# A change to a kernel

A Trainium2 kernel in raw Bass. Each change is traced through the code before it is run; then its result is given, and at the end why.

## The inputs

From the reference program:

~~~python
D_MODEL = 1024
BATCH = 1
SEQ = 512
DEPTH = 2
N_A_LAYERS = DEPTH // 2
N_B_LAYERS = DEPTH - N_A_LAYERS
LRU_WIDTH = D_MODEL * 3 // 2
LRU_BLOCKS = 16
LRU_BLOCK_W = LRU_WIDTH // LRU_BLOCKS
CONV_WIDTH = 4
LRU_C = 8.0
N_Q_HEADS = 16
N_KV_HEADS = 2
GROUP = N_Q_HEADS // N_KV_HEADS
HEAD_DIM = 64
ATT_WIDTH = N_Q_HEADS * HEAD_DIM
WINDOW = 128
BLOCK = 128
EPS = 1e-6
DEPTH_2 = 1
H_NSA = 4
H_DIL = 6
H_SB = 6
DIL_PAIRS = ((128, 1), (512, 4), (2048, 16))
N_DIL_GROUPS = len(DIL_PAIRS)
H_PER_DIL = H_DIL // N_DIL_GROUPS
CMP_LEN = 32
CMP_STRIDE = 16
CMP_HIDDEN = 128
SEL_BLOCK = 64
SEL_TOPK = 16
WIN_NSA = 512
Q_BLOCK = 128
D_FF = 4 * D_MODEL
N_SOFTMAX_HEADS = H_NSA + H_DIL
RMS_EPS = 1e-6
NEG_INF = -1e30
FORCE_BONUS = 1e4
NSA_Q_W = H_NSA * HEAD_DIM
NSA_KV_W = 6 * HEAD_DIM
NSA_GATE_W = 3 * H_NSA
DIL_W = 3 * H_DIL * HEAD_DIM
SB_W = 3 * H_SB * HEAD_DIM
D_PROJ = NSA_Q_W + NSA_KV_W + NSA_GATE_W + DIL_W + SB_W
D_CAT = (H_NSA + H_PER_DIL + H_SB) * HEAD_DIM
def setup_inputs(seed=0):
    out = dict(first_inputs(seed))
    for name, value in second_inputs(seed + 1).items():
        if name != "x":
            out[name + "_2"] = value
    return out
def setup_inputs(seed=0):
    import zlib
    import numpy as np
    out = dict(_drawn_inputs(seed))
    spreads = {}
    factors = {'a_norm_g': 4.885,
     'a_gate_r_b': 8.0,
     'a_gate_i_b': 8.0,
     'kv_norm_g': 8.0,
     'k_norm_g': 8.0,
     'b_norm_g': 8.0,
     'q_norm_g': 8.0,
     'sinks': 27.627,
     'norm_mix_2': 18.774,
     'norm_mlp_2': 27.88,
     'qk_gain_nsa_2': 40.587,
     'qk_gain_dil_2': 53.004,
     'cmp_pe_2': 24.816}
    for name, (base, spread) in spreads.items():
        noise = np.random.default_rng([zlib.crc32(name.encode()), seed]).standard_normal(out[name].shape)
        drawn = base * np.exp(spread * noise) if base else spread * noise
        out[name] = jnp.asarray(drawn.astype(out[name].dtype))
    for name, factor in factors.items():
        out[name] = (out[name] * factor).astype(out[name].dtype)
    return out
~~~

## The kernel

This version passes the check below. Parts that the changes do not touch are left out, as marked.

~~~python
from contextlib import ExitStack
import numpy as np
import concourse.bass as bass
from concourse import mybir
F32 = mybir.dt.float32
F32R = mybir.dt.float32r
ALU = mybir.AluOpType
ACT = mybir.ActivationFunctionType
AX = mybir.AxisListType
P = 128
D = 1024
S = 512
# ... lines 13 to 20 left out
UNIT = 1024
RING = 4
# ... lines 23 to 42 left out
U_G2 = U_G1 + 4
U_G3 = U_G2 + 4
U_OUT2 = U_G3 + 4
U_MLP = U_OUT2 + 8
MLP_CHUNKS = 4
UNITS = U_MLP + 16 * MLP_CHUNKS
U_POOL = U_GB
# ... lines 50 to 55 left out
def source_unit(u):
# ... lines 57 to 65 left out
    for first, count, at in ((U_G1, 4, 4), (U_F0, 1, 8), (U_G2, 4, 9), (U_F1, 1, 17), (U_F4, 1, 18), (U_G4, 4, 19), (U_F2, 2, 23),
                             (U_G3, 4, 25), (U_F3, 2, 29)):
# ... lines 68 to 82 left out
                  ("q", 1), ("k", 1), ("nsa", 4), ("dil", 2), ("sinks", 16), ("pe", 32), ("w2", 2 * HD)]:
    PC[_name] = _at
    _at += _n
NPAR = _at
A_P = 0
A_QRAW, A_SQH = 0, 2048
A_VS, A_KT, A_SG = 4096, 8192, 9728
A_OT, A_BIAS, A_TAB = 14208, 15232, 16512
A_SWA = A_BIAS + 768
A_HID, A_KCR, A_KCD = A_BIAS + 1024, A_BIAS + 1088, A_BIAS + 1152
A_RG = A_OT
A_END = A_TAB + 2048
A_PT1, A_PT2 = 1024, 5504
A_R0, A_R1, A_R2, A_SQG, A_CT, A_RAW = 0, 2048, 3584, 5120, 6656, 7168
A_CT1 = 5120
A_LT = 7552
A_ST = A_BIAS + 512
A_QRAW1 = A_SG + 2048
A_TANH = 2560
A_YT = (3584, A_BIAS + 256)
A_VD, A_VST, A_VN = 8576, 10112, 11648
A_OT2, A_VC4, A_HIDT, A_BIAS4, A_BIASD = 12160, 14208, 14464, 14720, 14720
T_D0, T_D1, T_D2, T_DC, T_STK, T_CMP = 0, 256, 768, 1280, 1792, 1920
NTAB = 2048
ITEMS1 = {-3: ("gate", 4, 8), 14: ("gate", 5, 6), 30: ("gate", 6, 6), 46: ("gate", 7, 6)}
TURNS2 = dict(zip((28, 30, 31, 33, 34, 36, 37, 39, 40, 42, 43, 45),
                  [("q", 0), ("q", 2), ("q", 4), ("k", 0), ("k", 2), ("k", 4), ("q", 1), ("q", 3), ("q", 5), ("k", 1), ("k", 5), ("k", 3)]))
LATE = "nnDnDnnDnDnnDnDnnDnDnnnn"
PIECE_STEPS = {"G1": (0, 1, 2, 3, 4, 5, 6, 7), "G2": (9, 12, 13, 14, 15, 16, 17, 18), "G3": (20, 23, 24, 25, 26, 27, 28, 29)}
PIECES = {step: (name, q // 2, q % 2) for name, steps in PIECE_STEPS.items() for q, step in enumerate(steps)}
# ... lines 113 to 118 stand in the diff
TAILS = {1: {-1: ((0, 0, 6),), 0: ((1, 0, 6), (0, 6, 7), (1, 6, 7)), 1: ((2, 0, 4),), TURN_LAG - 1: ((2, 4, 7), (3, 0, 4))},
         2: {-1: ((0, 0, 4),), 0: ((1, 0, 4),), 1: ((2, 0, 1),), TURN_LAG - 1: ((2, 1, 5), (0, 4, 5), (1, 4, 5))}}
BEGUN = {a: {m: max(end for parts in steps.values() for n, _, end in parts if n == m)
             for m in {n for parts in steps.values() for n, _, _ in parts}} for a, steps in TAILS.items()}
EVAC = {"gate": "D"}
SCORE_BANKS = {1: (0, 1, 2), 2: (0, 1, 2, 7)}
F_UNIT = {0: U_F0, 1: U_F1, 4: U_F4, 2: U_F2, 5: U_F5, 3: U_F3, 6: U_F6}
F_ORDER = (1, 4, 2, 5, 3, 6)
MIX_TILE = {0: 10, 1: 7, 2: 8, 3: 6, 4: 9, 5: 0}
MIX_ORDER = (3, 4, 0, 5, 2, 1)
Q_TILE, KS_TILE, KW_TILE = 2, 4, 5
SLOT2 = {"stick": 0, "nsa": 2, "dil": 2}
def plan():
    seg1 = [("wout", m, "X") for m in range(8)] + [("kv", t, "A") for t in range(4)] + [("ssq", 1, "N")]
    seg1 += [("gate", 0, "D"), ("gate", 1, "D"), ("rstd", 1, "B")] + [("q0", t, "A") for t in range(4)]
    seg1 += [("kT", j, "D") for j in range(2)] + [("q1", t, "A") for t in range(4)]
    seg1 += [("qT", j, "D") for j in range(4)] + [("gate", j, "D") for j in (2, 3)]
    seg1 += [("qT", j, "D") for j in range(4, 8)]
    seg2 = [("bout", m, "X") for m in range(8)] + [("G0", t, "A") for t in range(4)] + [("ssq", 2, "N")]
    seg2 += [("F", 0, "D"), ("rstd", 2, "B"), ("F", 1, "D")] + [("G4", t, "A") for t in range(4)]
    seg2 += [("hid", 0, "A"), ("hid", 1, "A"), ("F", 4, "D")] + [("nT", j, "D") for j in range(6)]
    seg2 += [("hT", 0, "A"), ("F", 2, "D"), ("kc", 0, "A"), ("F", 5, "D"), ("F", 3, "D"), ("kcT", 0, "A"), ("F", 6, "D")]
    pieces = [(name, t) for name in PIECE_STEPS for t in range(TB)]
    seg2 += [(name, t, "A") for name, t in pieces]
    at2 = {key: 7 for key in [("F", 6)] + pieces}
    bank, free, before = {}, {}, {}
    count = {"A": 0, "D": 0}
    for seg, items in ((seg1, ITEMS1), (seg2, {})):
        for i, (name, j, who) in enumerate(seg):
            key = (name, j)
# ... lines 149 to 152 left out
            elif who == "X":
# ... lines 154 to 156 left out
            earlier = [k for k in (item[:2] for item in seg[:i]) if bank[k] == bank[key]]
            before[key] = free[earlier[-1]] if earlier else None
        for key in (item[:2] for item in items.values()):
# ... lines 160 to 162 left out
    last = {bank[item[:2]]: free[item[:2]] for item in seg2}
    return bank, free, before, last
def attention_one():
    batches = [dict(kind="swa", head=h, pair=h // 2, half=h % 2, last=h % 2 == 1) for h in range(16)]
    groups = [dict(b=h, n=n, w=[128 if n == 0 else 256]) for h in range(16) for n in range(TB)]
    return batches, groups
def attention_two():
    def stick(p):
        return [dict(kind="stick", head=2 * p + h, pair=3 + p, half=h, last=h == 1) for h in range(2)]
    def nsa(p):
        return [dict(kind=kind, head=2 * p + h, x=x, pair=p, half=h, last=h == 1 and x == 2)
                for h in range(2) for x, kind in ((1, "sel"), (2, "win"))]
    cmp_ = [dict(kind="cmp", first=n, pair=None, half=0, last=False) for n in (0, 2)]
    dil = [dict(kind="dil", head=h, pair=2, half=h, last=h == 1) for h in range(2)]
# ... lines 177 to 212 left out
        for key in (extra or {}).get(i, ()):
# ... lines 214 to 216 left out
        for key in extra[i]:
# ... lines 218 to 220 left out
def two_block_kernel(nc, x_d, weights_d, params_d, tables_d, swa_d, ident_d, out_d):
    BANK, FREE, BEFORE, LAST_USE = plan()
    ctx = ExitStack()
    with ctx:
# ... lines 225 to 229 left out
        raw = sb("raw", [P, RING, UNIT])
        wh = sb("wh", [P, RING, UNIT], F32R)
        wl = sb("wl", [P, RING, UNIT], F32R)
# ... lines 233 to 244 left out
        hold = sb("hold", [P, 2])
# ... lines 246 to 285 left out
        held = sem("unit_held")
        high_done = sem("high_done")
        split_done = sem("split_done")
        units_done = sem("units_done")
# ... lines 290 to 346 left out
        done[("wout", 7)] = (units_done, U_KV)
        for t in range(4):
            done[("kv", t)] = (units_done, U_GA)
            done[("q0", t)] = (units_done, U_Q1)
            done[("q1", t)] = (units_done, U_GB)
            done[("G0", t)] = (units_done, U_F0)
            done[("G4", t)] = (units_done, U_G4 + 4)
            for n, (name, u) in enumerate((("G1", U_G1), ("G2", U_G2), ("G3", U_G3))):
                done[(name, t)] = (piece_done, 3 * n + t + 1) if t < TB - 1 else (units_done, u + 4)
        for j in range(8):
            u = U_GA + j if j < 2 else U_GB + j - 2
            done[("gate", j)] = (units_done, u + 1)
            done[("bout", j)] = (units_done, U_BOUT + j + 1)
            done[("out2", j)] = (units_done, U_OUT2 + j + 1)
        for j in range(7):
            done[("F", j)] = (units_done, F_UNIT[j] + 1)
        done[("hid", 0)] = done[("hid", 1)] = (units_done, U_F2)
        for key in ([("ssq", 1), ("rstd", 1), ("kT", 0), ("kT", 1)] + [("qT", j) for j in range(8)]
                    + [("ssq", 2), ("rstd", 2)] + [("nT", j) for j in range(6)] + [("hT", 0), ("kc", 0), ("kcT", 0)]
                    + [("ssq", 3), ("rstd", 3)]):
# ... lines 367 to 373 left out
        def _(sp_):
            def load(j, ahead, u):
                if ahead is not None:
                    sp_.wait_ge(split_done, ahead)
                sp_.dma_start(raw[:, j, :], weights_d[u].rearrange("a p n -> (a p) n")).then_inc(loaded[j], 16)
# ... lines 379 to 391 left out
            moved = (U_G0 // RING * RING, -(-U_OUT2 // RING) * RING)
# ... lines 393 to 438 left out
        def make_attention(a):
# ... lines 440 to 475 left out
            pairs = sorted(end_of[b] for b, batch in enumerate(batches) if batch["last"])
# ... lines 477 to 573 left out
            def pe_part(pe, item, tail, behind_scores=None):
                def scores(i):
# ... lines 576 to 584 left out
                    for k, w in enumerate(g["w"]):
# ... lines 586 to 588 left out
                        elif a == 2:
# ... lines 590 to 616 left out
                def values(i):
# ... lines 618 to 620 left out
                    if i == start_of[b]:
                        if ahead_in_bank(b) is not None:
                            pe.wait_ge(*fin_of(ahead_in_bank(b)))
                        elif a == 2:
# ... lines 625 to 637 left out
                def pair_turn(p):
                    for b, batch in enumerate(batches):
                        if batch["pair"] == pair_of[p] and (batch["last"] or batch["kind"] == "dil"):
# ... lines 641 to 655 left out
                for i in range(-LOOK - 1, ng + OUT_LAG):
# ... lines 657 to 674 left out
                    if i in part_at:
# ... lines 676 to 678 left out
                        item(key, range(KD * q // parts, KD * (q + 1) // parts))
                    if a == 2 and i in PIECES:
                        item(*PIECES[i])
                    for m, k0, k1 in TAILS[a].get(i - ng, ()):
                        if k0 > 0:
                            pass
                        elif m < 3:
# ... lines 686 to 689 left out
            def act_part(act, item, behind_scores=None):
# ... lines 691 to 740 left out
                    pr = probs_of(i)[:, 0:g["w"][0]]
                    act.activation(pr, pr, ACT.Exp).then_inc(s["sprobs"], 1)
                def copy_out(i):
                    for c, blocks in groups[i]["chunks"]:
                        if c % 2 == 1 or a == 1:
                            pt_copy(act, c, blocks, lambda o, i_: act.activation(o, i_, ACT.Copy))
                for i in range(-LOOK, ng + OUT_LAG):
                    if 0 <= i + LOOK < ng:
                        soft1(i + LOOK)
                    if a == 2 and i in TAKEN:
                        item(TAKEN[i])
                    if a == 2 and i == F6_HIGH:
                        act.wait_ge(s["scores"], groups[7]["strip0"] + 1)
                        item(("F", "high"))
                    if a == 2 and i == SCALES_AT:
                        item(("scales", 0))
                    if a == 2 and i - 1 in TURNS2:
                        name, m = TURNS2[i - 1]
                        act.wait_ge(*chunk_ready(chunk_of[name, m]))
                        src = B[3 + chunk_of[name, m] % 2][:]
                        scale = hsc[:, 2:3] if name == "q" else par[:, PC["dil"] + 1:PC["dil"] + 2]
                        if DIL_ORDER.index(TURNS2[i - 1]) == 0:
                            act.wait_ge(units_done, U_G3 + 4)
                        act.activation(dil_tile(name, m, 0), src, ACT.Copy, scale=scale)
                        act.activation(doubles[DIL_ORDER.index(TURNS2[i - 1]) % 2].rearrange("p t q -> p (t q)"), src, ACT.Copy,
                                       scale=scale).then_inc(chunk_taken(chunk_of[name, m])[0], 1)
                    if 0 <= i + LOOK - 1 < ng:
                        masked(i + LOOK - 1)
                    if i == -1 and a == 2:
                        behind_scores()
                    if 0 <= i < ng:
# ... lines 772 to 777 stand in the diff
                        if p >= 2:
                            act.wait_ge(s["pair_done"], p - 1)
                        act.activation(th[:, p % 2, :], sg[:, p, :], ACT.Tanh).then_inc(tanh_done, 1)
            last_of_chunk = {c: i for i, g in enumerate(groups) for c, _ in g["chunks"]}
            def pt_copy(eng, c, blocks, copy):
                eng.wait_ge(s["pt_ready"], c + 1)
                earlier = [k for k in range(c - slots, -1, -slots) if k in last_of_chunk]
                if earlier:
                    eng.wait_ge(s["o_done"], last_of_chunk[earlier[0]] + 1)
                n = len(blocks) * P
                copy(pt[:, c % slots, 0:n], B[3 + c % 2][:, 0:n]).then_inc(s[("pt_even", "pt_odd")[c % 2]], 1)
            def dve_part(dve, link, item):
                def bias_part(kind, k):
                    if kind == "dil":
                        return (ar(A_TAB + T_STK, 256), ar(A_R1, 512), ar(A_VC4, 512))[k]
                    return bias[:, 0:256 if kind == "swa" else 512]
                def make_bias(b):
                    kind = b["kind"]
                    if kind == "cmp":
                        for h in range(4):
                            last = dve.tensor_scalar(bias4[:, :, h, :], ar(A_TAB + T_CMP, TB, 32), -slope10(6 + h), None, ALU.mult)
                        link(last)
                        return
                    h = b["head"]
                    if kind == "swa":
                        parts = [(A_SWA - A_TAB, 256, float(np.exp2(np.float32(-8.0 * (h + 1) / 16))))]
                    elif kind in ("sel", "win"):
                        parts = [(T_DC, 512, slope10(6 + h))]
                    else:
                        parts = [(T_D0, 256, slope10(h)), (T_D1, 512, slope10(2 + h)), (T_D2, 512, slope10(4 + h))]
                    for k, (t, w, slope) in enumerate(parts):
                        last = dve.tensor_scalar(bias_part(kind, k), ar(A_TAB + t, w), -slope, None, ALU.mult)
                    link(last)
                def mask1(i):
# ... lines 812 to 823 left out
                    if kind == "cmp":
                        st = g["strip0"]
                        dve.wait_ge(s["scores"], st + 1)
                        for h in range(4):
                            e = dve.tensor_tensor_reduce(pr[:, 32 * h:32 * h + 32], score_bank(st)[:, 32 * h:32 * h + 32],
                                                         bias4[:, n, h, :], -1.0, 1e29, ALU.add, ALU.min, negc[:, n, h:h + 1])
# ... lines 830 to 832 left out
                    for k, w in enumerate(g["w"]):
# ... lines 834 to 843 left out
                        elif kind == "swa":
# ... lines 845 to 847 left out
                        dve.tensor_tensor_reduce(pr[:, 0:w], z, bb, -1.0, init, ALU.add, ALU.min, out_m)\
                           .then_inc(strip_read(st)[0], 1)
                        dve.wait_ge(*strip_read(st))
                def mask2(i):
# ... lines 852 to 859 left out
                    link(dve.tensor_tensor_scan(lt[:, ::-1], pr[:, ::-1], lt[:, ::-1], 0.0, ALU.add, ALU.add))
                    dve.tensor_tensor(pr, z, lt, ALU.subtract).then_inc(strip_read(g["strip0"])[0], 1)
# ... lines 862 to 865 left out
                def divisors(bi):
# ... lines 867 to 878 left out
                    if kind == "dil":
                        link(dve.tensor_reduce(den[:], rsum[:, ring_of[bi], :, :], AX.X, ALU.add))
# ... lines 881 to 884 left out
                def finish(bi):
# ... lines 886 to 908 left out
                    if kind == "swa":
                        dve.wait_ge(s["esum"], bi + 1)
                        dve.wait_ge(s["o_done"], ended)
                        link(dve.tensor_tensor(den[:].unsqueeze(2), ov[:, :, HD:HD + 1], esink[:, bi % 2, :].unsqueeze(2),
                                               ALU.add))
# ... lines 914 to 919 left out
                    if kind in ("sel", "win"):
                        for n in range(TB):
                            e = dve.scalar_tensor_tensor(out=dst[:, n, :], in0=o[:, n, :], scalar=den[:, n:n + 1], in1=dst[:, n, :],
                                                         op0=ALU.mult, op1=ALU.add)
# ... lines 924 to 927 left out
                def pair_out(p):
                    dve.wait_ge(*pair_turned(p))
                    to = batches[groups[pairs[p]]["b"]]["pair"]
                    if a == 1:
# ... lines 932 to 935 left out
                        link(dve.scalar_tensor_tensor(out=yt, in0=th[:, p % 2, :], scalar=1.0, in1=sg[:, p, :],
                                                      op0=ALU.add, op1=ALU.mult))
                        dve.tensor_tensor(yt, B[7][:], yt, ALU.mult).then_inc(s["pair_done"], 1)
                    else:
# ... lines 940 to 943 left out
                        dve.tensor_tensor(yl[:, to, :], src, yh[:, to, :], ALU.subtract).then_inc(chunk_taken(c)[0], 1)
                for i in range(-LOOK, ng + OUT_LAG):
# ... lines 946 to 951 left out
                    if a == 2 and i in (-1, F6_LOW):
                        item(("F", "scale" if i < 0 else "low"))
# ... lines 954 to 959 left out
                    if a == 2 and i in TAKEN:
                        item(TAKEN[i])
                    if a == 1 and 0 <= i - FIN_LAG < ng and i - FIN_LAG == end_of[groups[i - FIN_LAG]["b"]]:
                        finish(groups[i - FIN_LAG]["b"])
                    if a == 1 and i in evac_at:
                        item(evac_at[i])
                    if a == 1 and i - OUT_LAG in pairs:
                        pair_out(pairs.index(i - OUT_LAG))
            def pool_part(pool):
                def dilated_scales():
# ... lines 970 to 977 left out
                    pool.tensor_scalar(v, v, 1.0 / HD, EPS, ALU.mult, ALU.add).then_inc(scale_ask, 1)
# ... lines 979 to 983 left out
                    pool.tensor_scalar(y, y, -0.5, 1.5, ALU.mult, ALU.add).then_inc(scale_step, 1)
# ... lines 985 to 1003 left out
                                       raw_[:, :, m * HD:(m + 1) * HD].unsqueeze(2).to_broadcast([P, TB, 2, HD]),
                                       rq.unsqueeze(3).to_broadcast([P, TB, 2, HD]), ALU.mult).then_inc(dil_doubled, 1)
                def split_dil(k):
                    name, m = DIL_ORDER[k]
                    src = doubles[k % 2].rearrange("p t q -> p (t q)")
                    pool.wait_ge(*chunk_taken(chunk_of[name, m]))
                    pool.wait_ge(dil_doubled, min(k + 2, len(DIL_ORDER)))
                    rows = slice(HD, P) if name == "q" else slice(0, P)
                    pool.tensor_tensor(dil_tile(name, m, name == "k")[rows, :], src[rows, :], dil_tile(name, m, 0)[rows, :],
                                       ALU.subtract).then_inc(dil_split, 1)
                for k in range(len(DIL_ORDER) + 1):
                    if k < len(DIL_ORDER):
                        double(k)
                    if k > 0:
                        split_dil(k - 1)
            return pe_part, act_part, dve_part, len(pairs), lambda p: chunk_taken(chunk_of["pair", p]), pool_part
        def slope10(i):
            return float(np.exp2(np.float32(-8.0) * np.float32(i + 1) / np.float32(10)))
        nsink = sb("nsink", [P, 16])
        ATT1, ATT2 = make_attention(1), make_attention(2)
        @block.gpsimd
        def _(pool):
            pool.memset(hold[:], 0.0).then_inc(held, 1)
            pool.wait_ge(held, 1)
            def split(u, j, lap, first):
                pool.wait_ge(loaded[j], 16 * lap + 16)
                if not first:
                    pool.wait_ge(units_done, u - RING + 1)
                pool.tensor_tensor(hold[:], hold[:], hold[:], ALU.add).then_inc(held, 1)
                pool.tensor_scalar(wh[:, j, :], raw[:, j, :], 1.0, 1.0, ALU.mult, ALU.mult).then_inc(high_done, 1)
                pool.wait_ge(high_done, u + 1)
# ... lines 1035 to 1040 stand in the diff
                    split(u, u % RING, u // RING, u < RING)
                    u += 1
                if (end - u) // RING > 0:
                    with pool.Fori(u // RING, end // RING) as lap:
                        for j in range(RING):
                            split(RING * lap + j, j, lap, False)
                for u in range(max(u, end // RING * RING), end):
                    split(u, u % RING, u // RING, False)
            def split_pair(p):
                yt = ar(A_YT[p % 2], 512)
                pool.wait_ge(att[1]["pair_done"], p + 1)
                pool.tensor_scalar(yh[:, p, :], yt, 1.0, 1.0, ALU.mult, ALU.mult).then_inc(pair_high, 1)
                pool.wait_ge(pair_high, p + 1)
                pool.tensor_tensor(yl[:, p, :], yt, yh[:, p, :], ALU.subtract).then_inc(y_ready, 1)
            assert U_GB + 6 == U_BOUT and len(ITEMS1) == 4
            done_pairs = 0
            last = U_POOL
            pool.wait_ge(split_done, U_POOL)
            for n, step in enumerate(sorted(ITEMS1)):
                while 8 * done_pairs + 7 + TURN_LAG < step:
                    split_pair(done_pairs)
                    done_pairs += 1
                split_units(last, U_BOUT + n + 1)
# ... lines 1064 to 1070 stand in the diff
        def _(pe):
            def three(out, lh, ll, rh, rl, start, stop):
                pe.matmul(out, lh, rh, start=start, stop=False)
                pe.matmul(out, lh, rl, start=False, stop=False)
                return pe.matmul(out, ll, rh, start=False, stop=stop)
            def tile(w, j, k):
                return w[:, j, k * P:(k + 1) * P]
            def feature_major(u, j, out, ah, al, n=KD, ready=None, ks=None, rows=None):
                pe.wait_ge(split_done, u + 1)
                for k in ks or range(n):
                    if ready:
                        pe.wait_ge(ready[0], ready[1] + ready[2] * k)
                    r, y = rows[k] if rows else (k, k)
                    mm = three(out, tile(wh, j, r), tile(wl, j, r), ah[:, y, :], al[:, y, :], k == 0, k == n - 1)
                if k == n - 1:
                    mm.then_inc(units_done, 1)
            def free(key):
                if BEFORE[key]:
                    who, value = BEFORE[key]
                    pe.wait_ge(FREESEM[who], value)
            def token_major(u0, units, width, name, ah, al, ready=None, only=None):
                per = KD // units
                for u in only or range(u0, u0 + units):
                    pe.wait_ge(split_done, u + 1)
                    for kk in range(per):
                        k = (u - u0) * per + kk
                        if ready:
                            pe.wait_ge(ready[0], ready[1] + ready[2] * k)
                        cols = slice(kk * (UNIT // per), kk * (UNIT // per) + width)
                        for t in range(TB):
# ... lines 1101 to 1103 left out
                            mm = three(B[BANK[(name, t)]][:, 0:width], ah[:, k, ts], al[:, k, ts],
                                       wh[:, u % RING, cols], wl[:, u % RING, cols], k == 0, k == KD - 1)
                    mm.then_inc(units_done, 1)
# ... lines 1107 to 1142 left out
            def gate_products(g):
                for r in range(2):
                    u = ri_unit(g, r)
                    pe.wait_ge(split_done, u + 1)
                    for n, (ki, o) in enumerate(GATE_TILES):
# ... lines 1148 to 1153 left out
                        mm = three(B[t % 8][:], tile(wh, u % RING, n), tile(wl, u % RING, n), yh[:, XC[g] + ki, :],
                                   yl[:, XC[g] + ki, :], first, n == 6 or GATE_TILES[n + 1][1] != o)
                    mm.then_inc(units_done, 1)
# ... lines 1157 to 1172 left out
            for k in range(9):
                u = U_WOUT + k
                pe.wait_ge(split_done, u + 1)
                pe.wait_ge(y_ready, k // 3 + 1)
                for m in range(KD):
                    if k == 0 and m >= 2:
                        pe.wait_ge(sig_done, 6 * NG - 6 + m - 1)
                    mm = three(B[m][:], tile(wh, u % RING, m), tile(wl, u % RING, m), yh[:, k, :], yl[:, k, :], k == 0, False)
                mm.then_inc(units_done, 1)
            pe.wait_ge(split_done, U_WOUT + 12)
            pe.wait_ge(y_ready, NG)
            for m in range(KD):
                for k in range(9, 12):
                    u = U_WOUT + k
                    mm = three(B[m][:], tile(wh, u % RING, m), tile(wl, u % RING, m), yh[:, k, :], yl[:, k, :], False, k == 11)
                    if m == KD - 1:
                        mm.then_inc(units_done, 1)
# ... lines 1190 to 1223 left out
            def output_tile(a, m, ks):
                u, n = ((U_BOUT, KD), (U_OUT2, 6))[a - 1]
# ... lines 1226 to 1240 left out
            def f_tile(j, ks=None):
                u = done[("F", j)][1] - 1
                if ks is None or ks[0] == 0:
                    free(("F", j))
                feature_major(u, u % RING, B[BANK[("F", j)]][:], xh, xl, ks=ks)
# ... lines 1246 to 1254 left out
            for q, u in enumerate(U_W1):
                if q == 2:
                    f_tile(4)
                pe.wait_ge(split_done, u + 1)
                for l8 in range(8):
                    l = q * 8 + l8
                    for c in range(2):
                        rows = slice(HD * c, HD * c + HD)
                        cols = slice(l8 * P, (l8 + 1) * P)
                        mm = three(B[BANK[("hid", c)]][0:32, 0:P], ch[rows, l, :], cl[rows, l, :],
                                   wh[rows, u % RING, cols], wl[rows, u % RING, cols], l == 0, l == 31)
                mm.then_inc(units_done, 1)
# ... lines 1267 to 1296 left out
            def piece(name, t, half):
                u0, width = {"G1": (U_G1, 396), "G2": (U_G2, 384), "G3": (U_G3, 384)}[name]
# ... lines 1299 to 1301 left out
                for u in (u0 + 2 * half, u0 + 2 * half + 1):
                    pe.wait_ge(split_done, u + 1)
                    for kk in range(2):
                        k = 2 * (u - u0) + kk
                        cols = slice(512 * kk, 512 * kk + width)
                        mm = three(B[BANK[name, t]][:, 0:width], xh[:, k, ts], xl[:, k, ts], wh[:, u % RING, cols],
                                   wl[:, u % RING, cols], k == 0, k == KD - 1)
                    if t == TB - 1:
                        mm.then_inc(units_done, 1)
# ... lines 1311 to 1325 left out
            def mlp_chunk(c, first, later):
                if first:
                    first_two()
                for i in range(2 if first else 0, KD):
                    if later:
                        pe.wait_ge(up_read, KD * c + i - 3)
                    elif i >= 6:
                        pe.wait_ge(up_read, i - 5)
                    elif i < 4:
# ... lines 1335 to 1341 left out
                for m in range(KD):
                    if later or m >= 4:
                        pe.wait_ge(down_read, KD * c + m - 3)
                    elif m < 2:
# ... lines 1346 to 1354 left out
        def _(act):
# ... lines 1356 to 1369 left out
            def high_half(u):
                act.wait_ge(loaded[u % RING], 16 * (u // RING) + 16)
                if u >= RING:
                    act.wait_ge(units_done, u - RING + 1)
                act.activation(wh[:, u % RING, :], raw[:, u % RING, :], ACT.Copy).then_inc(high_done, 1)
            act.preload_act_table_set("exp_and_others")
            act.wait_ge(in_par, 16)
            high_half(0)
            for k in range(KD):
                high_and_square(0, k, (in_x[k // 2], 16))
                if k == 3:
                    high_half(1)
            high_half(2)
            act.wait_ge(lam_ask, 1)
            act.activation(sp[:, 1, :], sp[:, 1, :], ACT.Exp).then_inc(lam_done, 1)
            high_half(3)
# ... lines 1386 to 1390 left out
            def sigmoid(g, r):
                if r == 0 and 0 < g < NG - 1:
                    act.wait_ge(y_ready, g)
                act.wait_ge(units_done, ri_unit(g, r) + 1)
# ... lines 1395 to 1412 left out
            high_half(4)
            high_half(5)
            conv_high(0, 0)
            high_half(6)
            conv_high(0, 1)
            conv_high(0, 2)
            high_half(7)
            high_half(8)
            for g in range(1, NG):
                b = xb_unit(g, 0)
                high_half(b + 3)
                high_half(b + 4)
                conv_high(g, 0)
                high_half(b + 5)
                conv_high(g, 1)
                high_half(b + 6)
                sigmoid(g - 1, 0)
                conv_high(g, 2)
                high_half(b + 7)
                sigmoid(g - 1, 1)
                high_half(b + 8)
                decay(g - 1)
                high_half(b + 9)
                variance_root(g - 1)
                high_half(b + 10)
            high_half(U_WOUT + 1)
            high_half(U_WOUT + 2)
            sigmoid(NG - 1, 0)
            high_half(U_WOUT + 3)
            sigmoid(NG - 1, 1)
            decay(NG - 1)
            high_half(U_WOUT + 4)
            variance_root(NG - 1)
            for u in range(U_WOUT + 5, U_KV + 1):
                high_half(u)
            for m in range(KD):
                act.wait_ge(x_new, m + 1)
                act.activation(yh[:, m, :], x[:, m, :], ACT.Copy, scale=gain("g_kv", m)).then_inc(xh_ready, 1)
                if m == KD - 1:
                    high_half(U_KV + 1)
                act.activation(ar(A_P, KD, S)[:, m, :], x[:, m, :], ACT.Square).then_inc(sq_ready, 1)
            high_half(U_GA)
            for m in range(KD):
                act.activation(xh[:, m, :], x[:, m, :], ACT.Copy, scale=gain("g_b", m)).then_inc(xh_ready, 1)
            high_half(U_GA + 1)
            root()
            high_half(U_Q0)
            high_half(U_Q0 + 1)
# ... lines 1461 to 1472 left out
            high_half(U_Q0 + 2)
            root(P, TB * 2)
            high_half(U_Q0 + 3)
            take_rstd(1, B[BANK[("rstd", 1)]])
            for u in range(U_Q1, U_Q1 + 4):
                high_half(u)
# ... lines 1479 to 1520 left out
            def stick_high(f):
                p, key = (f - 1) % 3, f >= 4
                st = ar(A_ST, 512)
                act.wait_ge(evac_d, FREE[("F", f)][1])
# ... lines 1525 to 1530 left out
                    wait_done(act, (name, t))
                    act.activation(dst[:, t, :], B[BANK[(name, t)]][:, 0:384], ACT.Copy, scale=rx[:, t:t + 1]).then_inc(evac_a, 1)
            stick_high(1)
            take_values("G4", vst)
            for c in range(2):
                wait_done(act, ("hid", c))
                act.activation(hidt[0:31, c, :], B[BANK[("hid", c)]][0:31, 0:P], ACT.Gelu_apprx_tanh).then_inc(evac_a, 1)
            stick_high(4)
            for j in range(6):
                wait_done(act, ("nT", j))
                act.activation(q_stack(j) if j < 4 else side((KS_TILE, KW_TILE)[j - 4], 0), B[BANK[("nT", j)]][:], ACT.Copy,
                               scale=hsc[:, 1:2] if j < 4 else gain("nsa", j - 2)).then_inc(turned_high, 1)
            wait_done(act, ("hT", 0))
            bk = B[BANK[("hT", 0)]]
            act.activation(hid[:, 0, 0:31], bk[:, 0:31], ACT.Copy)
            act.activation(hid4[:, :, 0:31], bk[:, 32:63].unsqueeze(1).to_broadcast([P, 4, 31]), ACT.Copy).then_inc(evac_a, 1)
            wait_done(act, ("kc", 0))
            bk = B[BANK[("kc", 0)]]
            act.activation(kcr[0:31, :], bk[0:31, 0:HD], ACT.Copy)
            act.activation(ar(A_SQG, HD)[0:31, :], bk[0:31, 0:HD], ACT.Square, accum_out=skc[0:31, :])
            for h in range(4):
                rows = slice(32 * h, 32 * h + 32)
                e = act.activation(vc4[rows, h, :], bk[rows, HD:2 * HD], ACT.Copy)
            e.then_inc(evac_a, 1)
            stick_high(2)
            root(31, 1)
            act.preload_act_table_set("natural_log_exp_and_others")
            stick_high(5)
            stick_high(3)
            wait_done(act, ("kcT", 0))
# ... lines 1561 to 1567 stand in the diff
                    act.activation(v4[:, 1, 0:TB * 12], v4[:, 0, 0:TB * 12], ACT.Ln).then_inc(root_log, 1)
                    act.wait_ge(root_log, 1)
                    act.activation(v4[:, 1, 0:TB * 12], v4[:, 1, 0:TB * 12], ACT.Exp, scale=-0.5).then_inc(scale_root, 1)
                elif name == "G3":
                    take_values("G3", vd, (t,))
                else:
                    wait_done(act, key)
                    bk = B[BANK[key]]
                    act.activation({"G1": r1, "G2": r2}[name][:, t, :], bk[:, 0:384], ACT.Copy)
                    if name == "G1":
                        act.activation(gates[:, t, :], bk[:, 384:396], ACT.Copy, scale=rx[:, t:t + 1]).then_inc(gates_raw, 1)
                    act.wait_ge(heads_summed, 3 + t + TB * (name == "G2"))
                    act.activation(ar(A_CT1, 384), bk[:, 0:384], ACT.Square).then_inc(evac_a, 1)
                    if key == ("G1", TB - 1):
                        act.wait_ge(gates_raw, TB)
                        act.activation(gates[:], gates[:], ACT.Exp, scale=-1.0).then_inc(gates_exp, 1)
            ATT2[1](act, later, lambda: None)
            for m in range(KD):
                high_and_square(3, m, (x_new, 2 * KD + m + 1))
            root()
            up = ar(A_P + 4096, 2, 512)
            sq2 = ar(A_P + 5120, 2, 512)
            def mlp_chunk(c, first):
                for i in range(KD):
                    if first and i == 0:
                        take_rstd(3, B[5])
                    act.wait_ge(up_read, KD * c + i + 1)
                    if not first or i >= 2:
                        act.wait_ge(ff_ready, KD * c + i - 1)
                    act.activation(sq2[:, i % 2, :], up[:, i % 2, :], ACT.Square)
# ... lines 1598 to 1602 left out
        def _(dve):
# ... lines 1604 to 1611 left out
            def rsqrt(rows, cols, y):
# ... lines 1613 to 1618 left out
                link(dve.tensor_scalar(t, t, -0.5, 1.5, ALU.mult, ALU.add))
                return dve.tensor_tensor(y, r, t, ALU.mult)
            def low_part(k, dh, dl, name, high_count):
                dve.wait_ge(xh_ready, high_count)
                dve.scalar_tensor_tensor(out=dl[:, k, :], in0=x[:, k, :], scalar=gain(name, k), in1=dh[:, k, :],
                                         op0=ALU.mult, op1=ALU.subtract).then_inc(xl_ready, 1)
            def add_square(q, k):
                if k > 0:
                    sq = ar(A_P, KD, S)
                    dve.wait_ge(sq_ready, KD * q + k + 1)
                    dve.tensor_tensor(sq[:, 0, :], sq[:, 0, :], sq[:, k, :], ALU.add).then_inc(sq_added, 1)
                    dve.wait_ge(sq_added, (KD - 1) * q + k)
            def token_norm(q, bank):
                wait_done(dve, ("ssq", q))
                dve.tensor_scalar(v4[:, 0, 0:TB], bank[:, 0:TB], 1.0 / D, EPS, ALU.mult, ALU.add).then_inc(ssq_read, 1)
# ... lines 1634 to 1644 left out
            def low_half(u):
                dve.wait_ge(high_done, u + 1)
                dve.tensor_tensor(wl[:, u % RING, :], raw[:, u % RING, :], wh[:, u % RING, :], ALU.subtract)\
                   .then_inc(split_done, 1)
            low_half(0)
            for k in range(0, KD, 2):
# ... lines 1651 to 1653 left out
                if k == 2:
                    low_half(1)
                add_square(0, k)
                add_square(0, k + 1)
            low_half(2)
# ... lines 1659 to 1663 left out
            link(dve.tensor_scalar(s2, s1, 2.0, None, ALU.add))
# ... lines 1665 to 1668 left out
            for c in (15, 13, 11, 9, 7, 5, 3):
                link(dve.scalar_tensor_tensor(out=s3, in0=s3, scalar=1.0 / c, in1=s2, op0=ALU.add, op1=ALU.mult))
            link(dve.scalar_tensor_tensor(out=s3, in0=s3, scalar=1.0, in1=s1, op0=ALU.add, op1=ALU.mult))
            link(dve.tensor_scalar(s0, lam, -1.0, 0.0, ALU.mult, ALU.max))
            link(dve.scalar_tensor_tensor(out=s0, in0=s3, scalar=2.0, in1=s0, op0=ALU.mult, op1=ALU.add))
            link(dve.tensor_scalar(lam, s0, -8.0, None, ALU.mult))
            link(dve.tensor_scalar(nlam, s0, 8.0, None, ALU.mult))
            low_half(3)
# ... lines 1677 to 1683 left out
            def conv(g, i):
                t, xc = 3 * g + i, xcs[g % 2]
                dve.wait_ge(units_done, xb_unit(g, i) + 1)
                dve.tensor_tensor(ub[:, i, 3:515], B[rg_tile(g, "xb", i) % 8][:], rstd[:], ALU.mult).then_inc(xb_evac, 1)
                dve.wait_ge(xb_evac, t + 1)
                link(dve.tensor_scalar(xc[:, i, :], ub[:, i, 0:512], channel(g, i, 0), channel(g, i, 4), ALU.mult, ALU.add))
                for j in range(1, 4):
                    e = dve.scalar_tensor_tensor(out=xc[:, i, :], in0=ub[:, i, j:j + 512], scalar=channel(g, i, j),
                                                 in1=xc[:, i, :], op0=ALU.mult, op1=ALU.add)
# ... lines 1693 to 1695 left out
            def conv_low(g, i):
                dve.wait_ge(xc_high, 3 * g + i + 1)
                dve.tensor_tensor(yl[:, XC[g] + i, :], xcs[g % 2][:, i, :], yh[:, XC[g] + i, :], ALU.subtract).then_inc(xc_ready, 1)
            def gate_out(g, i):
                dve.wait_ge(units_done, gate_unit(g, i) + 1)
# ... lines 1701 to 1704 left out
            def variance(g):
                dve.wait_ge(decay_sq, g + 1)
                dve.scalar_tensor_tensor(out=th3[:], in0=rr[:], scalar=1.0, in1=th3[:], op0=ALU.add, op1=ALU.mult)\
                   .then_inc(var_ready, 1)
            def recurrence(g):
                dve.wait_ge(var_root, g + 1)
                link(dve.tensor_tensor(rg_i[g][:], rg_i[g][:], th3[:], ALU.mult))
                for i in range(3):
                    e = dve.tensor_tensor_scan(rr[:, i, :], aa[:, i, :], rg_i[g][:, i, :], 0.0, ALU.mult, ALU.add)
                link(e)
            def gated_output(g):
                link(dve.tensor_tensor(rr[:], rr[:], gts[g % 2][:], ALU.mult))
                if g == 2:
                    dve.wait_ge(units_done, ri_unit(NG - 1, 1) + 1)
                dve.tensor_scalar(yh[:, 3 * g:3 * g + 3, :], rr[:], 1.0, None, ALU.mult).then_inc(rg_high, 1)
            def output_low(g):
                dve.wait_ge(rg_high, g + 1)
                dve.tensor_tensor(yl[:, 3 * g:3 * g + 3, :], rr[:], yh[:, 3 * g:3 * g + 3, :], ALU.subtract).then_inc(y_ready, 1)
            dve.wait_ge(rstd_ready, 1)
            low_half(4)
            conv(0, 0)
            low_half(5)
            conv(0, 1)
            conv_low(0, 0)
            low_half(6)
# ... lines 1730 to 1732 left out
            low_half(7)
            conv_low(0, 2)
            gate_out(0, 1)
            low_half(8)
            for g in range(1, NG):
                b = xb_unit(g, 0)
                gate_out(g - 1, 2)
                low_half(b + 3)
                if g > 1:
                    recurrence(g - 2)
                low_half(b + 4)
# ... lines 1744 to 1750 left out
                low_half(b + 5)
                conv_low(g, 1)
                conv(g, 2)
                low_half(b + 6)
                conv_low(g, 2)
                low_half(b + 7)
                gated_input(g - 1)
                low_half(b + 8)
                gate_out(g, 0)
                variance(g - 1)
                low_half(b + 9)
                gate_out(g, 1)
                low_half(b + 10)
            gate_out(NG - 1, 2)
            low_half(U_WOUT + 1)
            recurrence(NG - 2)
            low_half(U_WOUT + 2)
            gated_output(NG - 2)
            output_low(NG - 2)
            low_half(U_WOUT + 3)
            gated_input(NG - 1)
            low_half(U_WOUT + 4)
            variance(NG - 1)
            low_half(U_WOUT + 5)
            recurrence(NG - 1)
            low_half(U_WOUT + 6)
            gated_output(NG - 1)
            output_low(NG - 1)
            for u in range(U_WOUT + 7, U_KV + 1):
                low_half(u)
            dve.wait_ge(y_ready, NG)
            for m in range(KD):
                wait_done(dve, ("wout", m))
                dve.tensor_tensor(x[:, m, :], B[m][:], x[:, m, :], ALU.add).then_inc(x_new, 1)
# ... lines 1785 to 1788 left out
            low_half(U_KV + 1)
            for m in range(KD):
                add_square(1, m)
            low_half(U_GA)
            for m in range(KD):
                low_part(m, xh, xl, "g_b", 2 * KD + m + 1)
            low_half(U_GA + 1)
            token_norm(1, B[BANK[("ssq", 1)]])
            low_half(U_Q0)
            low_half(U_Q0 + 1)
            def head_scales(n):
# ... lines 1800 to 1802 left out
                link(dve.tensor_scalar(v4[:, 0, 0:TB * n], v4[:, 0, 0:TB * n], 1.0 / HD, EPS, ALU.mult, ALU.add))
# ... lines 1804 to 1816 left out
            link(dve.tensor_reduce(head_view(0, 2), sqk[:].rearrange("p t (h d) -> p t h d", d=HD), AX.X, ALU.add))
# ... lines 1818 to 1829 left out
            low_half(U_Q0 + 2)
            low_half(U_Q0 + 3)
# ... lines 1832 to 1834 left out
            for u in range(U_Q1, U_Q1 + 4):
                low_half(u)
            sqh = ar(A_SQH, TB, 512)
            def norm_queries(half):
                qr = ar((A_QRAW, A_QRAW1)[half], TB, 512)
                dve.wait_ge(evac_a, FREE[(f"q{half}", TB - 1)][1])
                dve.tensor_reduce(head_view(0, 8), sqh[:].rearrange("p t (h d) -> p t h d", d=HD), AX.X, ALU.add)\
# ... lines 1842 to 1849 left out
            def low_part_of(key, count, dst, high, rows, scale):
                dve.wait_ge(heads_high, count)
                return dve.scalar_tensor_tensor(out=dst[rows, :], in0=B[BANK[key]][rows, :], scalar=scale[rows, :],
                                                in1=high[rows, :], op0=ALU.mult, op1=ALU.subtract)
# ... lines 1854 to 1869 left out
            for m in range(KD):
                wait_done(dve, ("bout", m))
                dve.tensor_tensor(x[:, m, :], B[m][:], x[:, m, :], ALU.add).then_inc(x_new, 1)
# ... lines 1873 to 1878 left out
            def sum_heads(name, count):
                dve.wait_ge(evac_a, FREE[(name, TB - 1)][1])
                dve.tensor_reduce(head_view(0, 6), sqg[:].rearrange("p t (h d) -> p t h d", d=HD), AX.X, ALU.add)\
# ... lines 1882 to 1886 left out
            wait_done(dve, ("F", 0))
            dve.tensor_tensor(ct, B[BANK[("F", 0)]][:], rstd[:], ALU.mult).then_inc(evac_d, 1)
            dve.wait_ge(evac_d, FREE[("F", 0)][1])
# ... lines 1890 to 1894 left out
            for half in range(2):
                e = dve.tensor_tensor(rawc[:, 16 * half:16 * half + 16, 0:31], cv[:, :, half:half + 31],
                                      pe_[:, 16 * half:16 * half + 16].unsqueeze(2).to_broadcast([P, 16, 31]), ALU.add)
# ... lines 1898 to 1900 left out
            dve.tensor_tensor(yl[:, 0:2, :], rc, yh[:, 0:2, :], ALU.subtract).then_inc(cmp_ready, 1)
# ... lines 1902 to 1909 left out
            def scale_f(j):
                wait_done(dve, ("F", j))
                if F_ORDER.index(j):
                    dve.wait_ge(heads_split, F_ORDER.index(j))
                dve.scalar_tensor_tensor(out=st, in0=B[BANK[("F", j)]][:], scalar=HD ** -0.5 if j < 4 else 1.0,
                                         in1=rstd[:], op0=ALU.mult, op1=ALU.mult).then_inc(evac_d, 1)
            def low_f(j):
                dve.wait_ge(pair_halves, F_ORDER.index(j) + 1)
                p = (j - 1) % 3
                if j < 4:
                    e = dve.tensor_tensor(stick_side(p, 0, 1), st, stick_side(p, 0, 0), ALU.subtract)
                else:
                    for which in (1, 2):
                        e = dve.scalar_tensor_tensor(out=stick_side(p, which, 1), in0=st, scalar=sides[:, which - 1:which],
                                                     in1=stick_side(p, which, 0), op0=ALU.mult, op1=ALU.subtract)
                e.then_inc(heads_split, 1)
            link(dve.tensor_reduce(sides[:], ident[:].rearrange("p (c d) -> p c d", c=2), AX.X, ALU.add))
# ... lines 1927 to 1930 left out
            for j in range(6):
                dve.wait_ge(turned_high, j + 1)
                rows = slice(HD, P) if j < 4 else slice(0, P)
                high = q_stack(j) if j < 4 else side((KS_TILE, KW_TILE)[j - 4], 0)
                low = high if j < 4 else side((KS_TILE, KW_TILE)[j - 4], 1)
                scale = hsc[:, 1:2] if j < 4 else gain("nsa", j - 2)
                dve.scalar_tensor_tensor(out=low[rows, :], in0=B[BANK[("nT", j)]][rows, :], scalar=scale[rows, :],
                                         in1=high[rows, :], op0=ALU.mult, op1=ALU.subtract).then_inc(evac_d, 1)
# ... lines 1939 to 1943 left out
            link(dve.tensor_scalar(v4[0:31, 0, 0:1], skc[0:31, :], 1.0 / HD, EPS, ALU.mult, ALU.add))
# ... lines 1945 to 1951 left out
            def item(key):
                name, j = key
                if name == "F":
                    (scale_f if j == "scale" else low_f)(6)
                elif name in ("G1", "G2"):
                    dve.wait_ge(evac_a, FREE[key][1])
                    at = 6 * (name == "G2")
                    dve.tensor_reduce(head_view(0, 12)[:, j, at:at + 6], ar(A_CT1, 384).rearrange("p (h d) -> p h d", d=HD), AX.X,
                                      ALU.add).then_inc(heads_summed, 1)
                    if key == ("G1", TB - 1):
                        dve.wait_ge(gates_exp, 1)
                        link(dve.tensor_scalar(gates[:], gates[:], 1.0, 1e35, ALU.add, ALU.min))
            ATT2[2](dve, link, item)
            for m in range(KD + 1):
                if m < KD:
                    wait_done(dve, ("out2", m))
                    dve.tensor_tensor(x[:, m, :], B[m][:], x[:, m, :], ALU.add).then_inc(x_new, 1)
# ... lines 1969 to 1976 left out
            def mlp_chunk(c, first):
                def relu(i):
                    dve.wait_ge(units_done, U_MLP + 16 * c + i + 1)
# ... lines 1980 to 1983 left out
                def low(i):
                    dve.wait_ge(up_sq, KD * c + i + 1)
                    dve.tensor_tensor(yl[:, i, :], sq2[:, i % 2, :], yh[:, i, :], ALU.subtract).then_inc(ff_ready, 1)
# ... lines 1987 to 1989 left out
                for m in range(KD):
                    dve.wait_ge(units_done, U_MLP + 16 * c + 8 + m + 1)
                    dve.tensor_tensor(x[:, m, :], B[4 + m % 4][:], x[:, m, :], ALU.add).then_inc(down_read, 1)
# ... lines 1993 to 2084 left out
~~~

## The check

Each version is built for the chip and then run in the instruction-level simulator with its race detector on. The run must end, and the outputs must be finite and agree with the reference within bounds. A version can fail by a data race, a semaphore race, a deadlock, NaN or inf, wrong values, a read of memory that it has not written, or a refusal by the build. The simulator fills memory that was never written with NaN and refuses most reads of bytes that still belong to an earlier tile.

## Change 1, to the kernel above

~~~diff
--- before.py
+++ after.py
@@ -113,6 +113,7 @@
 TAKEN = {PIECE_STEPS[name][2 * t + 1] + 1: (name, t) for name in PIECE_STEPS for t in range(TB)}
 GATES_AT = PIECE_STEPS["G1"][-1] + 1
 SCALES_AT = PIECE_STEPS["G2"][-1] + 6
+HIGHS_AT = {PIECE_STEPS[before][6 + n] + 1: (u + 2 * n, u + 2 * n + 1) for before, u in (("G1", U_G2), ("G2", U_G3)) for n in range(2)}
 WIDE_FROM = 36
 F6_HIGH, F6_LOW = 5, 6
 TURN_LAG, OUT_LAG = 5, 6
@@ -772,6 +773,9 @@
                         copy_out(i)
                     if 0 <= i + LOOK - 1 < ng:
                         soft2(i + LOOK - 1)
+                    if a == 2 and i in HIGHS_AT:
+                        for u in HIGHS_AT[i]:
+                            item(("high", u))
                     if a == 1 and i in pairs:
                         p = pairs.index(i)
                         act.wait_ge(evac_d, FREE[("gate", p)][1])
@@ -1035,6 +1039,13 @@
                 pool.tensor_tensor(wl[:, j, 0:512], raw[:, j, 0:512], wh[:, j, 0:512], ALU.subtract)
                 pool.tensor_tensor(wl[:, j, 512:1024], raw[:, j, 512:1024], wh[:, j, 512:1024], ALU.subtract)\
                     .then_inc(split_done, 1)
+            def low_half(u):
+                j = u % RING
+                pool.wait_ge(units_done, u - RING + 1)
+                pool.wait_ge(high_done, u + 1)
+                pool.tensor_tensor(wl[:, j, 0:512], raw[:, j, 0:512], wh[:, j, 0:512], ALU.subtract)
+                pool.tensor_tensor(wl[:, j, 512:1024], raw[:, j, 512:1024], wh[:, j, 512:1024], ALU.subtract)\
+                    .then_inc(split_done, 1)
             def split_units(first, end):
                 u = first
                 while u < end and (u % RING or u < RING):
@@ -1064,7 +1075,9 @@
                 last = U_BOUT + n + 1
             for p in range(done_pairs, 8):
                 split_pair(p)
-            split_units(last, U_OUT2)
+            split_units(last, U_G2)
+            for u in range(U_G2, U_OUT2):
+                low_half(u)
             ATT2[5](pool)
             split_units(U_OUT2, UNITS)
         @block.tensor
@@ -1561,7 +1574,9 @@
             act.activation(kcT[:, 0:31], B[BANK[("kcT", 0)]][:, 0:31], ACT.Copy, scale=gain("nsa", 1)).then_inc(evac_a, 1)
             def later(key):
                 name, t = key
-                if key == ("F", "high"):
+                if name == "high":
+                    high_half(t)
+                elif key == ("F", "high"):
                     stick_high(6)
                 elif name == "scales":
                     act.wait_ge(scale_ask, 1)
~~~

### Trace

1. Hunks in order.
- `HIGHS_AT` is a new module-level dict from ATT2 steps to pairs of units.
- `act_part` gains calls `item(("high", u))` after `soft2`, for a == 2 only.
- Pool gains `low_half(u)`. It waits on units_done and high_done, reads raw and wh, writes wl, and increments split_done.
- Pool's `split_units(last, U_OUT2)` becomes `split_units(last, U_G2)` plus `low_half` for U_G2..U_OUT2-1.
- ACT's `later` gains a branch that calls `high_half(t)`, which writes wh and increments high_done.

2. Values of the dict. `PIECE_STEPS["G1"][6]` = 6 and `[7]` = 7, so steps 7 and 8 carry (U_G2, U_G2+1) and (U_G2+2, U_G2+3). G2 gives 17 and 18, so step 18 carries (U_G3, U_G3+1) and step 19 carries (U_G3+2, U_G3+3). That is eight units, in ascending order. U_G3 = U_G2+4 and U_OUT2 = U_G3+4, so Pool's `range(U_G2, U_OUT2)` covers the same eight. Each unit gets one high_done and one split_done increment, as before.

3. Name dispatch. `name, t = key` gives "high" and u, and the first branch calls `high_half(u)`, defined earlier in the ACT function. No other `later` key is named "high", and `TAKEN` keys still fall through. The PE and DVE items never receive it. The dict's outer iterable uses globals that are already defined.

4. Can ACT overwrite wh while it is in use? `high_half(U_G2)` waits `units_done >= U_G1+1`. PE gives that increment in piece q = 6 (t = 3, half 0), at PE step 6, with the last matmul reading slot U_G1 % RING. Pool's own read of wh for that slot preceded split_done, which PE waited on. The second unit, U_G2+1, waits for U_G1+2, also given in q = 6. U_G2+2 and U_G2+3 wait for U_G1+3 and U_G1+4, given in q = 7. Both old readers of each slot are therefore ordered before the write.

5. Is raw present when ACT reads it? `high_half` waits `loaded[u % RING] >= 16 * (u // RING) + 16`, the same count as Pool's `split`. The loader refills a slot behind `split_done`. For these units Pool increments it only after `high_done >= u+1`, and the ACT copy has completed by then. Pool's own subtraction carries no loaded wait, but high_done is attached to an ACT instruction that waited for the load, so the DMA's bytes are ordered for Pool too.

6. Two engines now increment high_done. Can an ACT increment meet Pool's wait for an earlier unit? The first ACT increment needs units_done at U_G1+1. PE issues q = 6 only after q = 1 (t = 0, half 1), which waited `split_done >= U_G1+4`. That value comes after Pool's wait for high_done at U_G1+4 = U_G2, so all of Pool's high increments and waits through U_G1+3 are past. After that only ACT increments, in queue order, through U_G3+3. Between G2 and G3 nothing on Pool adds to it.
On the way back, `split(U_OUT2)` on Pool follows `low_half(U_OUT2-1)`, which waited for high_done at U_OUT2. Its increment therefore cannot precede ACT's last one. Both handovers are ordered.

7. wl on Pool. `low_half` waits `units_done >= u-RING+1`, covering PE's last read of the slot. Two halves, 0:512 and 512:1024, are written and the second increments split_done. This is the form `split` uses. The Trainium skill's GPSIMD Engine Reference says successive Pool instructions do not synchronise its cores, but that each core keeps to its own 16 partitions. A core finishes its share of the first half before its share of the second, and completion is counted over all eight cores, so the one increment covers both. The operands lie in SBUF, which Pool may access.

8. `hold` and `held` are not touched by `low_half`. The visible wait on held is for 1, met at the start, so fewer later increments starve nothing printed.

9. Loop boundaries in `split_units(last, U_G2)`. The prefix runs statically up to a multiple of 4. The Fori covers whole laps below U_G2 // 4, and the tail starts at `max(u, end // RING * RING)`. If U_G2 % 4 were 2, the tail would give two static units and `low_half` would begin at U_G2. No unit is lost or doubled. The later `split_units(U_OUT2, UNITS)` is unchanged.

10. Deadlock at ACT step 7. The new wait is for PE's q = 6 piece, at PE step 6. PE's tasks there precede its step 7 body, while ACT has already issued `soft1(7 + LOOK)`, `copy_out(7)` and `soft2`. PE step 6 work cannot want an ACT action later than these if the PE and ACT schedules run level; the left-out PE lines set the exact offsets. At step 8 the strongest wait is units_done at U_G1+4, the value `TAKEN[8] = ("G1", 3)` already waits for through `done`. Step 18 waits for PE step 17, and step 19 matches `TAKEN[19] = ("G2", 3)`, whose value is U_G2+4.

11. The opposite direction. PE first needs U_G2 and U_G2+1 at step 9, and its units 2 and 3 at step 12 (q = 3 is 14, q = 1 is 12). ACT supplies them at steps 7 and 8. Among ACT's needs up to step 8 are PE transposes and scores of step 8 or earlier, plus the TAKEN piece at step 7. None of these sits behind the step 9 piece. G3 starts at PE step 20, after ACT steps 18 and 19, and its half 1 comes at 23. The chain is ACT high, Pool low, PE piece, with no edge back.

12. Pool afterwards. `ATT2[5](pool)` follows the last low half. Its scales exchange is with ACT at SCALES_AT = 24, after step 19. ACT reaches 24 without needing Pool's scales, since step 19 precedes it in program order. The G3 splits PE needs at 20 to 29 are all issued before Pool enters that part.

13. Values. ACT Copy into the F32R `wh` is the operation already used for the early units. wl is raw minus the stored wh, so the split stays consistent with whatever rounding was applied. The skill's ScalarE page lists copy among the fillers in every table set, so the Exp/Ln set in use serves it.

14. Weighing. The riskiest new access is ACT's write of wh, with its shared high_done increment, for U_G2. PE's earlier `pe.wait_ge(split_done, u + 1)` in piece q = 1 and ACT's units_done wait close it. The remaining doubt is the unprinted offset of PE's steps against ACT's. The forecast is a clean run.

Verdict before the run: it passes the check (chance of passing: 87 in 100).

### Result

The version passed the check.

## Why change 1 passed

A near version failed with a data race:

~~~text
RaceCondition: Single-core race (core 0)
READ(hold) without proper synchronization with prior op WRITE(hold) which is Pool instruction #171, but this READ is only synchronized with Pool instructions through #170.
Prior Instruction I-493 :  PL TensorTensor wait:S[high_done]>=94 out=[dt.float32@hold_set:[[2, 128], [1, 2]]] in=[dt.float32@hold_set:[[2, 128], [1, 2]], dt.float32@hold_set:[[2, 128], [1, 2]]] op=AluOpType.add  update:S[unit_held]++1
Current Instruction I-498 :  PL TensorTensor wait:S[high_done]>=95 out=[dt.float32@hold_set:[[2, 128], [1, 2]]] in=[dt.float32@hold_set:[[2, 128], [1, 2]], dt.float32@hold_set:[[2, 128], [1, 2]]] op=AluOpType.add  update:S[unit_held]++1
~~~

From that version to this one:

~~~diff
--- before.py
+++ after.py
@@ -1044,5 +1044,4 @@
                 pool.wait_ge(units_done, u - RING + 1)
                 pool.wait_ge(high_done, u + 1)
-                pool.tensor_tensor(hold[:], hold[:], hold[:], ALU.add).then_inc(held, 1)
                 pool.tensor_tensor(wl[:, j, 0:512], raw[:, j, 0:512], wh[:, j, 0:512], ALU.subtract)
                 pool.tensor_tensor(wl[:, j, 512:1024], raw[:, j, 512:1024], wh[:, j, 512:1024], ALU.subtract)\
~~~

The easiest place to break was `hold`, which each `split` reads and rewrites. Successive adds are ordered because `split` then runs Pool's own `pool.tensor_scalar(wh[:, j, :], raw[:, j, :], 1.0, 1.0, ALU.mult, ALU.mult).then_inc(high_done, 1)` and waits `pool.wait_ge(high_done, u + 1)`. That increment comes from a Pool instruction behind the add, so the wait also covers the add.

In the new `low_half` the same wait is met by ACT's `high_half`. It no longer comes from a Pool instruction behind the add, so it does not cover the `hold` add of the `low_half` just before. The near version kept the `hold` add there. I-493 (wait `high_done>=94`) wrote `hold`, and I-498 (wait `high_done>=95`) read it while synchronised with Pool only through #170, not #171. The passing version has no `hold` access in `low_half`. The last add before `low_half` and the first add at `split(U_OUT2, ...)` are separated by the earlier split's wait on Pool's own increment.

The message states the checker's rule: a read must be synchronised with the prior Pool write, and queue order alone did not suffice.

The other accesses hold. ACT's write of `wh` waits for `loaded` and `units_done`. The `wl` writes wait for `units_done`, and PE gave that only after its wait on `split_done`.

The trace in hindsight. The forecast was right. Steps 4 to 7 carried it: slot reuse, loads, the two `high_done` handovers and `wl`. The gap is in step 8: it notes that "`hold` and `held` are not touched by `low_half`" but weighs only starvation, not what orders the `hold` add of `split(U_OUT2, ...)` behind the last one before U_G2. Step 6 treats the change of incrementer as a semaphore matter and does not ask which earlier Pool instructions the wait used to cover. Step 10 rested on left-out PE lines for the step offset. The pass settles that doubt and the handover doubt in the simulator. The chip is not run.

To carry over. When the increment behind a same-engine wait moves to another engine, list every earlier access of the waiting engine that the old increment proved complete, scratch such as `hold` included, and check what orders each now.
